# A change to a kernel

A Trainium2 kernel in raw Bass. Each change is traced through the code before it is run; then its result is given, and at the end why.

## The inputs

From the reference program:

~~~python
D_MODEL = 1024
BATCH = 1
SEQ = 512
DEPTH = 1
DEC_BATCH = 8
DEC_SEQ = 4
PAST_LEN = 4096
PAGE_SIZE = 128
ML_HEADS = 4
ML_DK = 128
ML_DV = 128
GLA_HEADS = 4
GLA_DK = 64
GLA_DV = 128
GLA_RANK = 16
GLA_TAU = 16.0
MIX_WIDTH = ML_HEADS * ML_DV + GLA_HEADS * GLA_DV
CHUNK = 64
N_MEM = 256
XA_HEADS = 4
XA_DH = D_MODEL // XA_HEADS
D_FF = 2816
EPS = 1e-6
IN_SIZES = (ML_HEADS * ML_DK, ML_HEADS * ML_DK, ML_HEADS * ML_DV, ML_HEADS, ML_HEADS, ML_HEADS * ML_DV,
            GLA_HEADS * GLA_DK, GLA_HEADS * GLA_DK, GLA_HEADS * GLA_DV, GLA_RANK, GLA_HEADS * GLA_DV)
D_IN = sum(IN_SIZES)
kernel_name = 'hymba_mlstm_gla_macaron_memxattn_step'
~~~

The reference program's inputs, by name, type and shape:

~~~text
x_prompt: float32 [1, 512, 1024]
x_sample: float32 [8, 4, 1024]
mem_prompt: float32 [1, 256, 1024]
cache_mem_k: float32 [1, 8, 256, 4, 256]
cache_mem_v: float32 [1, 8, 256, 4, 256]
state_mlstm_c: float32 [1, 8, 4, 128, 128]
state_mlstm_n: float32 [1, 8, 4, 128]
state_mlstm_m: float32 [1, 8, 4]
state_gla_s: float32 [1, 8, 4, 64, 128]
ffn1_norm_g: float32 [1, 1024]
ffn1_w_gate: float32 [1, 1024, 2816]
ffn1_w_up: float32 [1, 1024, 2816]
ffn1_w_down: float32 [1, 2816, 1024]
mix_norm_g: float32 [1, 1024]
w_in: float32 [1, 1024, 3608]
mlstm_b_i: float32 [1, 4]
mlstm_b_f: float32 [1, 4]
mlstm_out_g: float32 [1, 512]
gla_w_a2: float32 [1, 16, 256]
gla_b_a: float32 [1, 256]
gla_out_g: float32 [1, 512]
w_out: float32 [1, 1024, 1024]
xattn_norm_g: float32 [1, 1024]
mem_norm_g: float32 [1, 1024]
xattn_w_q: float32 [1, 1024, 1024]
xattn_w_k: float32 [1, 1024, 1024]
xattn_w_v: float32 [1, 1024, 1024]
xattn_w_o: float32 [1, 1024, 1024]
ffn2_norm_g: float32 [1, 1024]
ffn2_w_gate: float32 [1, 1024, 2816]
ffn2_w_up: float32 [1, 1024, 2816]
ffn2_w_down: float32 [1, 2816, 1024]
final_norm_g: float32 [1024]
~~~

## The kernel

This version passes the check below. Parts that the changes do not touch are left out, as marked.

~~~python
import concourse.bass as bass
from concourse import mybir
from contextlib import ExitStack
D = 1024
ND = D // 128
TP, B, TS = 512, 8, 4
NS = B * TS
T = TP + NS
HT = T // 2
FF = 2816
NF = FF // 128
H, DK, DV, GK = 4, 128, 128, 64
L = 128
NC = TP // L
MEM = 256
EPS = 1e-6
# ... lines 17 to 21 left out
C_ID, C_ONE, C_LEVEL, C_CAUSAL = 0, 128, 256, 256 + (LEVELS + 1) * 64
# ... lines 23 to 26 left out
G_FFN1, G_MIX, G_XA, G_MEM, G_FFN2, G_FIN, G_ML, G_GLA, G_BA, N_GAIN = 0, 8, 16, 24, 32, 40, 48, 52, 56, 58
LOG_EXP = "natural_log_exp_and_others"
# ... lines 29 to 31 left out
def build(nc, a, o):
    ctx = ExitStack()
    with ctx:
        sems = {}
        def sem(name):
            if name not in sems:
                sems[name] = ctx.enter_context(nc.semaphore(name))
            return sems[name]
        base = (nc.sbuf_base + 63) // 64 * 64
        AT_X = base
        AT_XN = AT_X + ND * T * 4
        AT_H = AT_XN + 2 * ND * T * 4
        AT_W = AT_H + 2 * NF * T * 4
        AT_MISC = AT_W + 8 * UNIT * 4
        END = AT_MISC + 32000
        def at(name, shape, offset, dt=F32):
            size = 4
            for n in shape[1:]:
                size *= n
            assert offset + size <= END, name
            return nc.alloc_sbuf_tensor_at(name, shape, dt, offset=offset), (offset + size + 31) // 32 * 32
# ... lines 53 to 57 left out
        h2_hi, p = at("h2_hi", [128, NF, T], AT_XN, F32R)
        h2_lo, p = at("h2_lo", [128, NF, T], p, F32R)
# ... lines 60 to 75 left out
        gains, p = at("gains", [128, N_GAIN], p)
        rinv, p = at("rinv", [128, T], p)
        acc, p = at("acc", [128, T], p)
        sq, sig, hf = [], [], []
        AT_SQ = p
# ... lines 81 to 110 left out
        z, p = at("z", [128, NZ, T], AT_H)
# ... lines 112 to 115 left out
        assert p <= AT_W
        lv_qk = []
        p = AT_H + NZ * T * 4
        for n in range(2):
            t_, p = at(f"lv_qk{n}", [128, 4, TP], p)
            lv_qk.append(t_)
        assert p <= AT_H + NZ * T * 4 + 8 * T * 4
        lv_e, p = at("lv_e", [128, 2, T], AT_SQ)
        lv_acc, p = at("lv_acc", [128, NC, H, 64], p)
        assert p <= AT_SQ + 6 * T * 4
# ... lines 126 to 144 left out
        assert p <= AT_H
# ... lines 146 to 152 left out
        y_raw, p = at("y_raw", [128, 2 * H, L], AT_SQ)
        assert p <= AT_SQ + 2 * T * 4
        y_tok, p = at("ym_tok", [128, 2 * H, L], AT_SQ + 3 * T * 4)
        assert p <= AT_SQ + 5 * T * 4
        p = AT_H + NZ * T * 4 + 8 * T * 4 + 2 * T * 4
# ... lines 158 to 161 left out
        gla_ring, p = at("gla_ring", [128, 2, B, DV], AT_H + (NZ + R_B) * T * 4)
        s_nrow, p = at("s_nrow", [NS, DK], p)
        assert p <= AT_H + (NZ + 10) * T * 4
        q_row, p = at("q_row", [128, H, T // 2], AT_H)
        assert p <= AT_H + Z_GQ * T * 4
        y_hi, _ = at("y_hi", [128, 2 * H, T], AT_H + Z_MK * T * 4, F32R)
        y_lo, _ = at("y_lo", [128, 2 * H, T], AT_H + Z_GV * T * 4, F32R)
        assert Z_MQ == Z_GV + H and Z_MV == Z_MK + H
        mem_hi, p = at("mem_hi", [128, ND, MEM], AT_H + Z_MO * T * 4, F32R)
        mem_lo, p = at("mem_lo", [128, ND, MEM], p, F32R)
        assert p <= AT_H + NZ * T * 4
        mem_nat, p = at("mem_nat", [128, 2, D], AT_H + Z_GQ * T * 4)
        assert p <= AT_H + Z_GV * T * 4
        mem_sq, p = at("mem_sq", [128, D], AT_H)
        assert p <= AT_H + Z_GQ * T * 4
        xq, after_xq = at("xq", [128, ND, T], AT_H + Z_MK * T * 4)
        mem_k_nat, p = at("mem_k_nat", [128, 2, D], AT_H)
        mem_v_nat, p = at("mem_v_nat", [128, 2, D], p)
        kv = [at("kv0", [128, 2, D], p)[0], at("kv1", [128, 2, D], after_xq)[0],
              at("kv2", [128, 2, D], after_xq + 2 * D * 4)[0], mem_k_nat]
        prob, p = at("prob", [128, H, MEM], p + 2 * D * 4)
        assert p <= AT_H + Z_MK * T * 4 and after_xq + 4 * D * 4 <= AT_H + NZ * T * 4
        kT = []
        p = AT_H + NZ * T * 4
# ... lines 186 to 188 left out
        probT, p = at("probT", [128, ND, 128], p)
        s_av = probT[:, 0:2, :].rearrange("p a b -> p (a b)")
        kv += [at("kv4", [128, 2, D], AT_H + NZ * T * 4)[0], at("kv5", [128, 2, D], AT_H + Z_MK * T * 4)[0],
               at("kv6", [128, 2, D], AT_H + Z_MK * T * 4 + 2 * D * 4)[0], mem_v_nat]
        K_BUF, V_BUF = (0, 1, 2, 3, 0, 1, 2, 3), (0, 4, 5, 6, 1, 2, 3, 7)
# ... lines 194 to 202 stand in the diff
        S_DIFF = [9 + 2 * n for n in range(LEVELS + 1)]
        S_QK = [k + 1 for k in S_DIFF]
        S_SCORES = [9] + [k + 2 for k in S_DIFF]
        S_SUM = S_SCORES[-1] + 1
        S_IN, S_OUT, S_ROWS = S_SUM + 1, S_SUM + 2, S_SUM + 3
        ident = const[:, C_ID:C_ID + 128]
        ones = const[:, C_ONE:C_ONE + 128]
# ... lines 210 to 217 left out
            q = 2 * (buf % 4)
            return ps[:, q:q + 2, 0:HT]
        def k_bank(n):
            return ps[:, 4 + n % 3, :].rearrange("p (k m) -> p k m", k=2)
        def set_of(tb):
# ... lines 223 to 228 stand in the diff
            return ps[:, q:q + 2, 0:2 * (DV + 1)].rearrange("p b (h x) -> p b h x", h=2)
        def halves(t2d):
            return t2d.rearrange("p (h t) -> p h t", h=2)
        B_N1 = 0
        U_UP1, B_UP1 = 0, 1
# ... lines 234 to 236 left out
        assert B_IN % 4 == 2
# ... lines 238 to 245 left out
        U_KV, B_KV = U_OUT + ND, (B_N3 + 1, B_N3 + 2, B_N3 + 5, B_N3 + 6)
        B_KT = (B_N3 + 3, B_N3 + 4)
        U_XQ, B_XQ = U_KV + 16, B_N3 + 7
        U_XO, B_XO = U_XQ + ND, B_XQ + ND
        B_N4 = B_XO + ND
        U_UP2, B_UP2 = U_XO + ND, B_N4 + 1
# ... lines 252 to 257 stand in the diff
        w_in, w_out = by_row(a["w_in"]), by_row(a["w_out"])
        wq, wo = by_row(a["xattn_w_q"]), by_row(a["xattn_w_o"])
        gate = [by_row(a["ffn1_w_gate"]), by_row(a["ffn2_w_gate"])]
        up = [by_row(a["ffn1_w_up"]), by_row(a["ffn2_w_up"])]
        down = [by_row(a["ffn1_w_down"]), by_row(a["ffn2_w_down"])]
        DN_K = [(0, 8), (8, 15), (15, 22)]
# ... lines 264 to 267 left out
        def _(sp):
            raw_ready = [sem(f"raw_ready{n}") for n in range(4)]
            lo_done = sem("lo_done")
            sp.dma_start(const[:, 0:C_LEVEL], a["consts"][:, 0:C_LEVEL]).then_inc(sem("const_in"), 16)
            for c in range(NC):
                sp.dma_start(xp_nat[:, c, :], a["x_prompt"][0, c * L:(c + 1) * L, :]).then_inc(sem(f"x_in{c}"), 16)
            def load(slot, src, free):
                if free is not None:
                    sp.wait_ge(lo_done, free)
                kts, cols = src.shape[1], src.shape[2]
                dst = raw[slot][:, 0:kts * cols].rearrange("p (k c) -> p k c", k=kts)
                sp.dma_start(dst, src).then_inc(raw_ready[slot], 16)
            def load_up(n, u0, first=0):
                for k in range(4 * first):
                    load(k, (gate, up)[k % 2][n][:, :, 128 * (k // 2):128 * (k // 2) + 128], None)
                with sp.Fori(0, NF // 2 - first) as i:
# ... lines 284 to 287 left out
            def load_down(n, u0):
                with sp.Fori(0, 2) as i:
                    for k in range(12):
                        lo, hi = DN_K[k % 3]
                        load((u0 + k) % 4, down[n][:, lo:hi, bass.ds(i * 512 + 128 * (k // 3), 128)],
                             i * 12 + (u0 + k - 3))
            def load_blocks(w, u0, bodies, col, step=512):
                with sp.Fori(0, bodies) as i:
# ... lines 296 to 300 left out
            sp.wait_ge(lo_done, U_IN + 1 - 3)
            gate_unit = raw[(U_IN + 1) % 4][:, :].rearrange("p (k c) -> p k c", k=8)
            sp.dma_start(gate_unit[:, :, 0:H], w_in[:, :, COL_MI:COL_MI + H]).then_inc(sem("gate_i_in"), 16)
            sp.wait_ge(sem("gate_i_in"), 16)
            sp.dma_start(gate_unit[:, :, 32:32 + H], w_in[:, :, COL_MF:COL_MF + H])\
# ... lines 306 to 309 left out
            load_blocks(w_out, U_OUT, 2, 0)
            for u in range(16):
                w, c, kt = (wk, wv)[u // 8], (u // 4) % 2, 2 * (u % 4)
                load((U_KV + u) % 4, w[:, kt:kt + 2, 512 * c:512 * c + 512], U_KV + u - 3)
            load_blocks(wq, U_XQ, 2, 0)
# ... lines 315 to 320 stand in the diff
            def link(ins):
                steps[0] += 1
                ins.then_inc(sem("pool_chain"), 1)
                pool.wait_ge(sem("pool_chain"), steps[0])
            pool.wait_ge(sem("x_in3"), 16)
# ... lines 326 to 332 left out
            pool.wait_ge(sem("evac"), B_IN)
            pool.memset(gla_a[64:128, :, :, 0:64], 0.0).then_inc(sem("zeros_set"), 1)
            pool.wait_ge(sem("zeros_set"), 1)
            pool.wait_ge(sem("norm_inv"), 2)
# ... lines 337 to 341 left out
            pool.wait_ge(sem("pe_unit"), U_IN + NZ)
# ... lines 343 to 364 left out
            pool.dma_start(o["mlstm_m_p"][0, 0].rearrange("(h a) -> h a", a=1), rows[:, R_M, TP - 1:TP])\
# ... lines 366 to 369 left out
            pool.dma_start(o["mlstm_m_s"][0].rearrange("b h -> h b"),
                           rows[:, R_M, TP + TS - 1:T:TS], allow_slow_non_contiguous=True)\
# ... lines 372 to 375 left out
            for n in range(6):
                pool.wait_ge(sem("evac"), B_UPD[n] + 1)
                for e in range(2):
                    seqs = slice(4 * (n % 2), 4 * (n % 2) + 4)
# ... lines 380 to 393 left out
            pool.wait_ge(sem("pe_unit"), U_OUT + ND)
            load_cache(a["cache_mem_k"], 0, K_BUF[0])
            pool.wait_ge(sem("evac"), B_KV[1] + 1)
            pool.dma_start(mem_k_out, mem_k_nat[:, :, :]).then_inc(sem("k_stored"), 16)
            pool.wait_ge(sem("pe_unit"), U_KV + 16)
            for b in (1, 2):
                load_cache(a["cache_mem_k"], b, K_BUF[b])
            pool.wait_ge(sem("evac"), B_KV[3] + 1)
# ... lines 402 to 412 left out
            for b in range(1, 4):
                load_cache(a["cache_mem_v"], b, V_BUF[b])
            for b in range(4, 7):
                pool.wait_ge(sem("kT_mm"), 4 * (b + 2))
                load_cache(a["cache_mem_v"], b, V_BUF[b])
# ... lines 418 to 429 stand in the diff
            pe_unit, evac = sem("pe_unit"), sem("evac")
            steps = [0]
            def link(ins):
                steps[0] += 1
                ins.then_inc(sem("act_chain"), 1)
                act.wait_ge(sem("act_chain"), steps[0])
            def split(u0, i=0, per=0):
                act.wait_ge(raw_ready[u0 % 4], 16 * (u0 // 4 + 1) + i * (4 * per))
                if u0 >= 2:
                    act.wait_ge(pe_unit, i * per + (u0 - 1))
                act.activation(w_hi[u0 % 2][:, :], raw[u0 % 4][:, :], ACT.Copy).then_inc(sem("hi_done"), 1)
            def square(r, src, ready, value, i=0, per=0):
                act.wait_ge(ready, value)
                if r >= 2:
                    act.wait_ge(sem("acc_done"), i * per + (r - 1))
                act.activation(sq[r % 2][:, :], src, ACT.Square).then_inc(sem("sq_done"), 1)
            def norm_inverse(g, buf):
                act.preload_act_table_set(LOG_EXP)
                act.wait_ge(sem("norm_mm"), g + 1)
                act.activation(halves(sig[0][:, :]), pair(buf), ACT.Ln, bias=EPS, scale=1.0 / D).then_inc(evac, 1)
                act.wait_ge(evac, buf + 1)
                act.activation(rinv[:, :], sig[0][:, :], ACT.Exp, scale=-0.5).then_inc(sem("norm_inv"), 1)
            def norm_hi(gain, d, ready, value):
                if value:
                    act.wait_ge(ready, value)
                dst = xn2_hi if gain == G_FFN2 else xn_hi
                act.activation(dst[:, d, :], x[:, d, :], ACT.Copy, scale=gains[:, gain + d:gain + d + 1])\
                   .then_inc(sem("xnh_done"), 1)
            act.dma_start(xs_nat[:, :], a["x_sample"].rearrange("b t d -> (b t) d")).then_inc(sem("xs_in"), 16)
            rows_of = [("ffn1_norm_g", G_FFN1, 8), ("mix_norm_g", G_MIX, 8), ("xattn_norm_g", G_XA, 8),
                       ("ffn2_norm_g", G_FFN2, 8), ("final_norm_g", G_FIN, 8),
# ... lines 461 to 465 left out
            act.preload_act_table_set(LOG_EXP)
# ... lines 467 to 470 left out
            for c in range(NC):
                act.wait_ge(sem("xT_mm"), c + 1)
                act.activation(x[:, 0:4, c * L:(c + 1) * L], ps[:, 2 * c, :].rearrange("p (d t) -> p d t", d=4), ACT.Copy)\
# ... lines 474 to 476 left out
            split(0)
# ... lines 478 to 481 left out
            split(1)
# ... lines 483 to 488 left out
            norm_inverse(0, B_N1)
            def ffn_up(n, u0, b0):
                act.preload_act_table(ACT.Sigmoid)
                with act.Fori(0, NF // 2) as i:
                    for k in range(4):
                        j = k // 2
                        if k % 2 == 0:
                            split(u0 + k + 2, i, 4)
                            act.wait_ge(evac, i * 4 + (b0 + k + 1))
                            act.activation(sig[j][:, :], sq[j][:, :], ACT.Sigmoid).then_inc(sem("sig_done"), 1)
                        else:
                            split(u0 + k + 2, i, 4)
                            act.wait_ge(evac, i * 4 + (b0 + k + 1))
                            act.activation((h_hi, h2_hi)[n][:, bass.ds(i * 2 + j, 1), :].rearrange("p a t -> p (a t)"),
                                           hf[j][:, :], ACT.Copy).then_inc(sem("hh_done"), 1)
            def block_done(d, b0, r0, gain):
                if gain is not None:
                    norm_hi(gain, d, evac, b0 + d + 1)
                square(r0 + d, x[:, d, :], evac, b0 + d + 1)
            def ffn_down(u0, b0, r0, gain):
                for k in range(24):
                    if k == 23 and gain is not None:
                        split(u0 + k + 2)
                    if k % 3 == 2:
                        block_done(k // 3, b0, r0, gain)
                    if k < (23 if gain is not None else 22):
                        split(u0 + k + 2)
# ... lines 516 to 540 left out
            def kv_evac(n):
                act.wait_ge(pe_unit, U_KV + 4 * n + 4)
                dst, q = (mem_k_nat, mem_v_nat)[n // 2], 2 * (B_KV[n] % 4)
                cols = slice(512 * (n % 2), 512 * (n % 2) + 512)
                act.activation(dst[:, 0, cols], ps[:, q, :], ACT.Copy, scale=mem_r[:, 0, 0:1])
                act.activation(dst[:, 1, cols], ps[:, q + 1, :], ACT.Copy, scale=mem_r[:, 0, 1:2]).then_inc(evac, 1)
            def mem_kT_evac(n):
                q = 2 * (B_KT[n] % 4)
                act.wait_ge(sem("mem_kT_mm"), n + 1)
                act.activation(kT[0][:, 4 * n:4 * n + 4, :], ps[:, q:q + 2, :].rearrange("p b (k m) -> p (b k) m", k=2),
                               ACT.Copy).then_inc(evac, 1)
# ... lines 552 to 554 left out
            def level_exp(n):
                act.wait_ge(sem("lv_diff"), n)
                link(act.activation(lv_e[:, :, :], lv_e[:, :, :], ACT.Abs))
                act.activation(lv_e[:, :, :], lv_e[:, :, :], ACT.Exp, scale=-1.0 / TAU).then_inc(sem("lv_exp"), 1)
# ... lines 559 to 562 left out
            for k in range(NZ):
                split(U_IN + k + 2)
                if k == S_DECAY:
# ... lines 566 to 568 left out
                    act.activation(lv_e[:, :, :], lv_e[:, :, :], ACT.Ln, bias=1.0).then_inc(sem("log_decay"), 1)
                if k in S_DIFF:
                    level_exp(S_DIFF.index(k) + 1)
                if k == S_SUM:
                    act.wait_ge(sem("lv_qk"), LEVELS + 1)
                    act.activation(lv_e[:, :, :], decay[:, :, :], ACT.Exp, scale=1.0 / TAU).then_inc(sem("in_exp"), 1)
                if k == S_IN:
                    act.wait_ge(sem("in_diff"), 1)
                    act.activation(lv_e[:, :, :], lv_e[:, :, :], ACT.Exp, scale=1.0 / TAU).then_inc(sem("in_exp"), 1)
                if k == S_IN:
# ... lines 579 to 581 left out
                    act.activation(rows[:, R_T, :], rows[:, R_T, :], ACT.Ln, bias=1.0).then_inc(sem("log_rows"), 1)
# ... lines 583 to 597 left out
            def weights_exp(c):
                act.wait_ge(sem("w_arg"), c + 1)
                act.activation(ew[:, :, :], ew[:, :, :], ACT.Exp).then_inc(sem("w_exp"), 1)
            def key_tokens(c):
# ... lines 602 to 604 left out
                for h in range(H):
                    ins = act.activation(kw_tok[:, h, :], ps[:, 4, h * DK:(h + 1) * DK], ACT.Copy,
                                         scale=cols[:, c, 1, h:h + 1])
                ins.then_inc(sem("kw_done"), 1)
            def value_tokens(c):
                act.wait_ge(sem("v_mm"), c + 1)
                act.activation(v_tok, by_head(5), ACT.Copy).then_inc(sem("v_done"), 1)
# ... lines 612 to 615 left out
                act.activation(gv_tok[:, :, :], by_head(7), ACT.Copy).then_inc(sem("gv_done"), 1)
# ... lines 617 to 625 left out
            def chunk_scales(c):
                act.wait_ge(sem("ssr_done"), c + 1)
                link(act.activation(rstd[:, :], ss8[:, :], ACT.Ln, bias=EPS, scale=1.0 / DV))
                act.activation(rstd[:, :], rstd[:, :], ACT.Exp, scale=-0.5).then_inc(sem("rstd_done"), 1)
                act.wait_ge(sem("rstd_done"), c + 1)
                for h in range(H):
                    ins = act.activation(y_tok[:, H + h, :], ps[:, 2, h * DV:(h + 1) * DV], ACT.Copy,
                                         scale=rstd[:, H + h:H + h + 1])
                ins.then_inc(sem("y_gla"), 1)
            def chunk_hi(c):
                act.wait_ge(sem("y_gated"), 2 * c + 2)
                act.activation(y_hi[:, :, c * L:(c + 1) * L], y_raw[:, :, :], ACT.Copy).then_inc(sem("ym_hi"), 1)
            def sample_copies():
                act.wait_ge(sem("tok_mm"), 1)
                act.activation(v_s[:, 0:DV], ps[:, 6, 128:256], ACT.Copy).then_inc(sem("v_done"), 1)
                act.activation(gv_s, ps[:, 6, 384:512], ACT.Copy).then_inc(sem("gv_done"), 1)
                for r in range(2):
                    ins = act.activation(gk_s[:, 64 * r:64 * r + 64], ps[:, 6, 256 + 64 * r:320 + 64 * r], ACT.Copy,
                                         scale=of_half[:, r:r + 1])
                ins.then_inc(sem("gk_done"), 1)
                act.wait_ge(sem("w_arg"), NC + 1)
                act.activation(ew_s, ew_s, ACT.Exp).then_inc(sem("w_exp"), 1)
                act.wait_ge(sem("cols_made"), 2)
                act.activation(kw_s, ps[:, 6, 0:DK], ACT.Copy, scale=scol[:, 3:4]).then_inc(sem("kw_done"), 1)
# ... lines 650 to 667 left out
            link(act.activation(rstd[:, 0:2], ss8[:, 0:2], ACT.Ln, bias=EPS, scale=1.0 / DV))
            act.activation(rstd[:, 0:2], rstd[:, 0:2], ACT.Exp, scale=-0.5).then_inc(sem("rstd_done"), 1)
            act.wait_ge(sem("rstd_done"), NC + 1)
            act.activation(y_tok[:, 1, :], ps[:, 4, 0:DV], ACT.Copy, scale=rstd[:, 1:2]).then_inc(sem("y_gla"), 1)
            act.wait_ge(sem("y_gated"), 2 * NC + 1)
            act.activation(y_hi[:, :, TP:T], ys, ACT.Copy).then_inc(sem("ym_hi"), 1)
            residual(U_OUT, OUT_BUF, 8, None, beside_w_out)
            for u in range(16):
                if u == 2:
                    norm_inverse(2, B_N3)
                if u < 13:
                    split(U_KV + u + 2)
# ... lines 680 to 683 left out
                if u >= 13:
                    split(U_KV + u + 2)
# ... lines 686 to 692 left out
            with act.Fori(0, 2) as i:
                for k in range(4):
                    split(U_XQ + k + 2, i, 4)
            def exp_rows(n_mx, heads, scores, dst):
                for h in range(heads):
                    ins = act.activation(dst(h), scores(h), ACT.Exp, bias=xmx[:, h:h + 1], scale=1.0 / 16,
                                         accum_out=xmx[:, 4 + h:5 + h])
                ins.then_inc(sem("x_exp"), 1)
            def sample_k(b):
                for part in (0, 2):
# ... lines 703 to 705 left out
                    act.activation(kT[1 + b % 2][:, 2 * part:2 * part + 2, :], k_bank(4 * b + part), ACT.Copy)\
# ... lines 707 to 713 left out
            def prompt_out(tb):
                act.wait_ge(sem("av_mm"), tb + 1)
                q = set_of(tb)
                act.activation(xn_hi[:, :, tb * 128:tb * 128 + 128],
                               ps[:, q:q + 2, :].rearrange("p b (k t) -> p (b k) t", k=4), ACT.Copy)\
# ... lines 719 to 737 left out
            prompt_out(3)
            act.wait_ge(sem("pT_mm"), NC + 2)
            act.activation(xn_hi[:, :, TP:T].rearrange("p (h d) t -> p h d t", h=H),
                           ps[:, 6, 0:256].rearrange("p (d h t) -> p h d t", d=2, h=H), ACT.Copy)\
               .then_inc(sem("av_hi"), 1)
# ... lines 743 to 756 stand in the diff
            steps = [0]
            def link(ins):
                steps[0] += 1
                ins.then_inc(sem("dve_chain"), 1)
                dve.wait_ge(sem("dve_chain"), steps[0])
            def split(u0, i=0, per=0):
                dve.wait_ge(sem("hi_done"), i * per + (u0 + 1))
                dve.tensor_tensor(w_lo[u0 % 2][:, :], raw[u0 % 4][:, :], w_hi[u0 % 2][:, :].bitcast(F32),
                                  ALU.subtract).then_inc(sem("lo_done"), 1)
            def add_square(r):
                dve.wait_ge(sem("sq_done"), r + 1)
                if r % ND == 0:
                    dve.wait_ge(sem("norm_inv"), r // ND + 1)
                    dve.tensor_copy(acc[:, :], sq[r % 2][:, :]).then_inc(sem("acc_done"), 1)
                else:
                    dve.wait_ge(sem("acc_done"), r)
                    dve.tensor_tensor(acc[:, :], acc[:, :], sq[r % 2][:, :], ALU.add).then_inc(sem("acc_done"), 1)
            def norm_lo(g, gain, d):
                hi, lo = (xn2_hi, xn2_lo) if gain == G_FFN2 else (xn_hi, xn_lo)
                dve.wait_ge(sem("xnh_done"), 8 * g + d + 1)
                dve.scalar_tensor_tensor(out=lo[:, d, :], in0=x[:, d, :], scalar=gains[:, gain + d:gain + d + 1],
                                         in1=hi[:, d, :].bitcast(F32), op0=ALU.mult, op1=ALU.subtract)\
                   .then_inc(sem("xnl_done"), 1)
            link(dve.memset(acc[:, TP:T], 0.0))
            for c in range(NC):
                if c == 3:
                    dve.wait_ge(sem("gain_mm"), 1)
                    dve.tensor_copy(gains[:, :], ps[:, 0, 256:256 + N_GAIN])
                    dve.tensor_copy(x[:, :, TP:T], ps[:, 0, 0:ND * NS].rearrange("p (d t) -> p d t", d=ND))\
# ... lines 786 to 789 left out
            split(0)
            for d in range(5):
                norm_lo(0, G_FFN1, d)
            split(1)
            for d in range(5, ND):
                norm_lo(0, G_FFN1, d)
            for c in range(NC + 1):
                n = L if c < NC else NS
                dve.wait_ge(sem("act_chain"), c + 1)
                dve.tensor_scalar(acc[0:n, c * L:c * L + n], ident[0:n, 0:n], x_ss[0:n, c:c + 1], None, ALU.mult)\
                   .then_inc(sem("ss_diag"), 1)
            dve.wait_ge(sem("norm_inv"), 1)
            def ffn_up(n, u0, b0):
                p0 = NF * n
                with dve.Fori(0, NF // 2) as i:
                    for k in range(4):
                        j = k // 2
                        if k % 2 == 0:
                            dve.wait_ge(pe_unit, i * 4 + (u0 + k + 1))
                            dve.tensor_tensor(halves(sq[j][:, :]), pair(b0 + k), halves(rinv[:, :]), ALU.mult)\
                               .then_inc(evac, 1)
                            split(u0 + k + 2, i, 4)
                        else:
                            dve.wait_ge(sem("sig_done"), i * 2 + (p0 + j + 1))
                            dve.tensor_tensor(sq[j][:, :], sq[j][:, :], rinv[:, :], ALU.mult)\
# ... lines 815 to 819 left out
                            dve.wait_ge(pe_unit, i * 4 + (u0 + k + 1))
                            dve.tensor_tensor(halves(hf[j][:, :]), pair(b0 + k), halves(sig[j][:, :]), ALU.mult)\
                               .then_inc(evac, 1)
                            split(u0 + k + 2, i, 4)
                            dve.wait_ge(sem("hh_done"), i * 2 + (p0 + j + 1))
                            fb = bass.ds(i * 2 + j, 1)
                            dve.tensor_tensor((h_lo, h2_lo)[n][:, fb, :].rearrange("p a t -> p (a t)"), hf[j][:, :],
                                              (h_hi, h2_hi)[n][:, fb, :].bitcast(F32).rearrange("p a t -> p (a t)"),
                                              ALU.subtract).then_inc(sem("hl_done"), 1)
            def add_block(d, buf, scale):
                dve.scalar_tensor_tensor(out=halves(x[:, d, :].rearrange("p a t -> p (a t)")), in0=pair(buf),
                                         scalar=scale, in1=halves(x[:, d, :].rearrange("p a t -> p (a t)")),
                                         op0=ALU.mult, op1=ALU.add).then_inc(evac, 1)
            def block_lo(d, r0, g, gain):
                if gain is not None:
                    norm_lo(g, gain, d)
                add_square(r0 + d)
            def ffn_down(u0, b0, r0, g, gain):
                for k in range(24):
                    if k % 3 == 2:
                        d = k // 3
                        dve.wait_ge(pe_unit, u0 + k + 1)
                        add_block(slice(d, d + 1), b0 + d, 0.5)
                        if k == 23 and gain is not None:
                            split(u0 + k + 2)
                        block_lo(d, r0, g, gain)
                    if k < (23 if gain is not None else 22):
                        split(u0 + k + 2)
            def residual(u0, bufs, r0, g, gain, beside):
                for k in range(ND):
                    dve.wait_ge(pe_unit, u0 + k + 1)
# ... lines 851 to 870 left out
            dve.wait_ge(sem("norm_inv"), 2)
# ... lines 872 to 884 left out
            def level_diff(n):
# ... lines 886 to 888 left out
                if half <= 16:
                    dst = lv_e[:, :, :].rearrange("p f t -> p (f t)").rearrange("p (b t) -> p b t", t=2 * half)
# ... lines 891 to 893 left out
                else:
                    dst = lv_e[:, :, 0:TP].rearrange("p f (b t) -> p f b t", t=2 * half)
# ... lines 896 to 990 left out
            for k in range(NZ):
                dve.wait_ge(pe_unit, U_IN + k + 1)
# ... lines 993 to 1127 left out
            def sample_stats():
# ... lines 1129 to 1135 left out
                dve.tensor_tensor(q_in_s, ps[:, 7, 128:128 + H * NS].rearrange("p (h t) -> p h t", h=H),
                                  z[:, Z_MQ:Z_MQ + H, TP:T], ALU.mult).then_inc(sem("q_in_done"), 1)
# ... lines 1138 to 1244 left out
            dve.wait_ge(sem("norm_inv"), 3)
            dve.wait_ge(evac, B_XQ)
            for k in range(ND):
                dve.wait_ge(pe_unit, U_XQ + k + 1)
                dve.tensor_tensor(halves(xq[:, k, :]), pair(B_XQ + k), halves(rinv[:, :]), ALU.mult).then_inc(evac, 1)
# ... lines 1250 to 1287 left out
            for b in range(B):
                ins = dve.tensor_copy(q_pad[:, :, b, TS * b:TS * b + TS], xq[:, :, TP + TS * b:TP + TS * b + TS])
# ... lines 1290 to 1332 left out
            dve.wait_ge(sem("av_hi"), NC + 1)
            dve.tensor_tensor(xn_lo[:, :, TP:T].rearrange("p (h d) t -> p h d t", h=H),
                              ps[:, 6, 0:256].rearrange("p (d h t) -> p h d t", d=2, h=H),
                              xn_hi[:, :, TP:T].rearrange("p (h d) t -> p h d t", h=H).bitcast(F32), ALU.subtract)\
               .then_inc(sem("av_lo"), 1)
# ... lines 1338 to 1348 stand in the diff
            def mm(out, lhsT, rhs, start=True, stop=True):
                return pe.matmul(out, lhsT, rhs, start=start, stop=stop)
            pe.wait_ge(sem("const_in"), 16)
            for c in range(NC):
                if c == 3:
# ... lines 1354 to 1361 left out
                for d in range(ND):
                    ins = pe.transpose(ps[:, 2 * c + d // 4, 128 * (d % 4):128 * (d % 4) + 128],
                                       xp_nat[:, c, d * 128:d * 128 + 128], ident)
                ins.then_inc(sem("xT_mm"), 1)
            def norm(g, buf):
                if g == 0:
                    pe.wait_ge(sem("ss_diag"), NC + 1)
                else:
                    pe.wait_ge(sem("acc_done"), 8 * g)
                if buf >= 4:
                    pe.wait_ge(evac, buf - 3)
                mm(pair(buf)[:, 0, :], ones, acc[:, 0:HT])
                mm(pair(buf)[:, 1, :], ones, acc[:, HT:T]).then_inc(sem("norm_mm"), 1)
            def unit(u, buf, hi, lo, k0, nk, first, last, only=None, made=None, base_=0, half_=None):
                for j in (range(nk) if only is None else (only,)):
                    wh = w_hi[u % 2][:, 128 * j:128 * j + 128]
                    wl = w_lo[u % 2][:, 128 * j:128 * j + 128]
                    for n, (w, m) in enumerate(((wh, hi), (wl, hi), (wh, lo))):
                        if made is not None and n in (0, 2):
                            pe.wait_ge(made[n // 2], base_ + j + 1)
                        for half in (range(2) if half_ is None else (half_,)):
                            ins = mm(ps[:, 2 * (buf % 4) + half, 0:HT], w, m[:, k0 + j, half * HT:(half + 1) * HT],
                                     first and j == 0 and n == 0, last and j == nk - 1 and n == 2)
                if (only is None or only == nk - 1) and half_ != 0:
                    ins.then_inc(pe_unit, 1)
            LAG, NORM_AT = 5, 6
            XN_MADE = (sem("xnh_done"), sem("xnl_done"))
            def first_two(u0, b0, hi, lo, made, base_, g=None):
                norm_at = ND + 1 if g == 0 else NORM_AT
                pe.wait_ge(lo_done, u0 + 1)
                if b0 > 3:
                    pe.wait_ge(evac, b0 - 3)
                for d in range(ND + LAG):
                    if d == norm_at and g is not None:
                        norm(g, b0 - 1)
                    if d < ND:
                        unit(u0, b0, hi, lo, 0, 8, True, True, d, made, base_)
                    if d == LAG:
                        pe.wait_ge(lo_done, u0 + 2)
                        if b0 > 2:
                            pe.wait_ge(evac, b0 - 2)
                    if d >= LAG:
                        unit(u0 + 1, b0 + 1, hi, lo, 0, 8, True, True, d - LAG)
            def step(u, b, hi, lo, i=0):
                pe.wait_ge(lo_done, i * 4 + (u + 1))
                pe.wait_ge(evac, i * 4 + (b - 3))
                unit(u, b, hi, lo, 0, 8, True, True)
            def blocks(u0, b0, bodies, hi, lo, made=None, base_=0, g=None):
                if made is not None:
                    first_two(u0, b0, hi, lo, made, base_, g)
                    for k in (2, 3):
                        step(u0 + k, b0 + k, hi, lo)
                    bodies, u0, b0 = bodies - 1, u0 + 4, b0 + 4
# ... lines 1415 to 1423 stand in the diff
                        lo, hi = DN_K[k % 3]
# ... lines 1425 to 1430 stand in the diff
            def decay_product():
                pe.wait_ge(evac, B_IN + Z_GV)
                pe.wait_ge(sem("small_in"), 16 * 6)
                for n in range(2):
                    for half in range(2):
                        ins = mm(ps[:, 4 + 2 * n + half, 0:HT], a2w[:, 128 * n:128 * n + 128],
                                 z[0:RANK, Z_GA, half * HT:(half + 1) * HT])
                for h in range(H):
                    rr, id32 = slice(NS * h, NS * h + NS), const[0:NS, 0:NS]
                    mm(ps[rr, 4, 320:320 + NS + B], id32, const[0:NS, C_SCAUSAL:C_SCAUSAL + NS + B])
                    for n in range(3):
                        ins = mm(ps[rr, 4, 320 + B + NS * (n + 1):320 + B + NS * (n + 2)], id32,
                                 const[0:NS, C_LEVEL + 64 * n:C_LEVEL + 64 * n + NS])
                ins.then_inc(sem("a2_mm"), 1)
            def level_scores(n):
# ... lines 1446 to 1454 left out
                for c in range(NC):
                    for pr in range(2):
                        at_ = (c * 2 + pr) * 64
                        for j in range(2 if n <= LEVELS else 1):
                            for r in range(2):
                                rr = slice(64 * r, 64 * r + 64)
                                bank = 4 + 2 * (n % 2) + r
                                tt = slice(c * L + 64 * j, c * L + 64 * j + 64)
                                if n <= LEVELS:
                                    ins = mm(ps[64 * j:64 * j + 64, bank, at_:at_ + 64], k_[rr, pr, tt],
                                             q_[rr, pr, tt])
                                else:
                                    ins = mm(ps[0:64, bank, at_:at_ + 64], k_[rr, pr, tt],
                                             q_[rr, pr, c * L + 64:c * L + 128])
                if n == LEVELS + 1:
                    pe.wait_ge(sem("lv_masked"), n)
                    for m in range(3):
                        for h in range(H):
                            rr, pr = slice(64 * (h % 2), 64 * (h % 2) + 64), h // 2
                            k_ = s_lv[rr, m - 1, 1, pr, :] if m else z[rr, Z_GK + pr, TP:T]
                            q_ = s_lv[rr, m - 1, 0, pr, :] if m else z[rr, Z_GQ + pr, TP:T]
                            ins = mm(ps[NS * h:NS * h + NS, 4, NS * m:NS * m + NS], k_, q_)
                ins.then_inc(sem("lv_mm"), 1)
            for k in range(2, NZ):
                pe.wait_ge(lo_done, U_IN + k + 1)
                pe.wait_ge(evac, B_IN + k - (3 if k < Z_GV else 1))
                unit(U_IN + k, B_IN + k if k < Z_GV else k % 2, xn_hi, xn_lo, 0, 8, True, True)
# ... lines 1482 to 1485 left out
                if k == S_ROWS + 1:
# ... lines 1487 to 1492 left out
                    for h in range(H):
                        ins = mm(ps[:, 6, 64 + NC * h:64 + NC * (h + 1)], sel[:, h, :], rows[:, R_WI, L - 1:TP:L])
                    ins.then_inc(sem("cols_mm"), 1)
            def spread(bank, r, tt, n):
                for h in range(H):
                    ins = mm(ps[:, bank, h * n:h * n + n], sel[:, h, :], rows[:, r, tt])
                return ins
            def to_tokens(bank, zb, blocks_, tt, n):
                for h in range(blocks_):
                    ins = pe.transpose(ps[0:n, bank, h * 128:h * 128 + 128], z[:, zb + h, tt], ident)
                return ins
            def weights(c):
                tt = slice(c * L, (c + 1) * L)
# ... lines 1506 to 1529 left out
            def outputs(c):
# ... lines 1531 to 1535 left out
                for h in range(H):
                    dst = sums(0)[:, h // 2, h % 2, :]
# ... lines 1538 to 1544 left out
                for h in range(H):
                    dst = ps[:, 2, h * DV:(h + 1) * DV]
# ... lines 1547 to 1585 left out
            def sample_heads():
# ... lines 1587 to 1613 left out
                mm(ps[:, 6, 0:H * B], kw_s, own_head[:, :]).then_inc(sem("n_mm"), 1)
# ... lines 1615 to 1645 left out
            def out_half(k, half):
                pe.wait_ge(lo_done, U_OUT + k + 1)
# ... lines 1648 to 1679 left out
            for u in range(16):
                buf = B_KV[u // 4]
                pe.wait_ge(lo_done, U_KV + u + 1)
                if u % 4 == 0:
                    pe.wait_ge(evac, buf - 3)
                for kt in range(2):
                    k = 2 * (u % 4) + kt
                    cols = slice(512 * kt, 512 * kt + 512)
                    for mb in range(2):
                        dst, toks = ps[:, 2 * (buf % 4) + mb, :], slice(128 * mb, 128 * mb + 128)
# ... lines 1690 to 1692 left out
                ins.then_inc(pe_unit, 1)
# ... lines 1694 to 1722 left out
            def sample_scores(b):
# ... lines 1724 to 1726 left out
                for dd in range(2):
                    for h in range(H):
                        ins = mm(ps[32 * h:32 * h + 32, 7, 0:MEM], q_pad[:, 2 * h + dd, b, :],
                                 kT[1 + b % 2][:, 2 * h + dd, :], b == 0 and dd == 0, b == B - 1 and dd == 1)
                ins.then_inc(sem("ssc_mm"), 1)
            def prompt_scores(tb):
# ... lines 1733 to 1735 left out
                for h in range(H):
                    for dd in range(2):
                        ins = mm(ps[:, q + h // 2, MEM * (h % 2):MEM * (h % 2) + MEM],
                                 xq[:, 2 * h + dd, tb * 128:tb * 128 + 128], kT[0][:, 2 * h + dd, :], dd == 0, dd == 1)
                ins.then_inc(sem("sc_mm"), 1)
            def prompt_pT(tb):
                q = set_of(tb)
                pe.wait_ge(sem("p_ready"), tb + 1)
                for k in range(ND):
                    ins = pe.transpose(ps[:, q + k // 4, 128 * (k % 4):128 * (k % 4) + 128],
                                       prob[:, k // 2, 128 * (k % 2):128 * (k % 2) + 128], ident)
                ins.then_inc(sem("pT_mm"), 1)
            def prompt_av(tb):
                q = set_of(tb)
                pe.wait_ge(sem("pT_copied"), tb + 1)
                for k in range(ND):
                    for mb in range(2):
                        ins = mm(ps[:, q + k // 4, 128 * (k % 4):128 * (k % 4) + 128],
# ... lines 1754 to 1786 left out
            for mb in range(2):
                ins = pe.transpose(ps[:, 4, 128 * mb:128 * mb + 128], prob[:, 0, 128 * mb:128 * mb + 128], ident)
            ins.then_inc(sem("pT_mm"), 1)
            pe.wait_ge(sem("pT_copied"), NC + 1)
            for b in range(B):
                buf = V_BUF[b]
                pe.wait_ge(sem(f"kv_in{buf}"), 16 * (K_BUF.count(buf) + V_BUF[:b + 1].count(buf)))
                for mb in range(2):
                    for h in range(H):
                        ins = mm(ps[32 * h:32 * h + 32, 5, 0:256], q_pad[:, H * mb + h, b, :],
# ... lines 1797 to 1799 left out
            for dd in range(2):
                ins = pe.transpose(ps[:, 6, 128 * dd:128 * dd + 128], s_av[:, 128 * dd:128 * dd + 128], ident)
            ins.then_inc(sem("pT_mm"), 1)
            pe.wait_ge(lo_done, U_XO + 1)
            for half in range(2):
                pe.wait_ge(sem("av_lo"), NC - 1 if half == 0 else NC + 1)
                unit(U_XO, B_XO, xn_hi, xn_lo, 0, 8, True, True, half_=half)
            for k in range(1, 4):
                pe.wait_ge(lo_done, U_XO + k + 1)
# ... lines 1809 to 1827 stand in the diff
        "xattn_norm_g", "mem_norm_g", "xattn_w_q", "xattn_w_k", "xattn_w_v", "xattn_w_o", "ffn2_norm_g",
        "ffn2_w_gate", "ffn2_w_up", "ffn2_w_down", "final_norm_g"]
_OUTS = [("y_prompt", (1, TP, D)), ("y_sample", (B, TS, D)), ("mem_k", (1, 1, MEM, H, D // H)),
         ("mem_v", (1, 1, MEM, H, D // H)), ("mlstm_c_p", (1, 1, H, DK, DV)), ("mlstm_n_p", (1, 1, H, DK)),
         ("mlstm_m_p", (1, 1, H)), ("gla_s_p", (1, 1, H, GK, DV)), ("mlstm_c_s", (1, B, H, DK, DV)),
         ("mlstm_n_s", (1, B, H, DK)), ("mlstm_m_s", (1, B, H)), ("gla_s_s", (1, B, H, GK, DV))]
def _constants(np):
# ... lines 1835 to 1848 left out
    c[:, C_RESTART:C_RESTART + T] = np.where(t < TP, t % L != 0, t % TS != 0)
# ... lines 1850 to 1873 left out
~~~

## The check

Each version is built for the chip and then run in the instruction-level simulator with its race detector on. The run must end, and the outputs must be finite and agree with the reference within bounds. A version can fail by a data race, a semaphore race, a deadlock, NaN or inf, wrong values, a read of memory that it has not written, or a refusal by the build. The simulator fills memory that was never written with NaN and refuses most reads of bytes that still belong to an earlier tile.

## Change 1, to the kernel above

~~~diff
--- before.py
+++ after.py
@@ -194,9 +194,12 @@
         q_pad, _ = at("q_pad", [128, ND, B, 32], AT_SQ)
         xmx, p = at("xmx", [128, 4 * H], p)
         assert p <= AT_W
-        yf, p = at("yf", [128, ND, T], AT_H)
-        yf_tok, p = at("yf_tok", [128, NC + 1, D], p)
+        yf, p = at("yf", [128, ND, T], AT_W - 2 * ND * T * 4)
+        yf_tok, p = at("yf_tok", [128, NC, D], p)
         assert p <= AT_W
+        yf_s, p = at("yf_s", [NS, D], AT_SQ + T * 4)
+        assert p <= AT_SQ + 3 * T * 4
+        y_r, p = at("y_r", [128, 2, NC + 1], AT_SQ + 4 * T * 4)
         ps = ctx.enter_context(nc.psum_tensor("ps", [128, 8, 512], F32))
         gg_sig = [sq[0], sig[0], sq[1], sig[1]]
         S_DECAY = 7
@@ -223,6 +226,8 @@
             return 2 * ((tb + 1) % 2)
         def head(j):
             return z[:, Z_MQ + j, :] if j < H else z[:, Z_GV + j - H, :]
+        def y_set(c):
+            return 2 * ((B_DN2 + ND + c) % 4)
         def by_head(bank, n=L):
             return ps[:, bank, 0:H * n].rearrange("p (h t) -> p h t", h=H)
         def sums(q):
@@ -252,6 +257,7 @@
         U_DN2, B_DN2 = U_UP2 + 2 * NF, B_UP2 + 2 * NF
         B_N5 = B_DN2 + ND
         U_END = U_DN2 + 3 * ND
+        Y_SS = 2 * ((B_DN2 + ND - 1) % 4)
         def by_row(w):
             return w[0].rearrange("(kt p) c -> p kt c", p=128)
         wk, wv = by_row(a["xattn_w_k"]), by_row(a["xattn_w_v"])
@@ -315,6 +321,14 @@
             load_blocks(wo, U_XO, 2, 0)
             load_up(1, U_UP2)
             load_down(1, U_DN2)
+            for c in range(NC):
+                sp.wait_ge(sem("y_act"), c + 1)
+                sp.wait_ge(sem("y_dve"), c + 1)
+                sp.dma_start(o["y_prompt"][0, c * L:(c + 1) * L, :], yf_tok[:, c, :]).then_inc(sem("y_out"), 16)
+            sp.wait_ge(sem("y_act"), NC + 1)
+            sp.wait_ge(sem("y_dve"), NC + 1)
+            sp.dma_start(o["y_sample"].rearrange("b t d -> (b t) d"), yf_s[:, :]).then_inc(sem("y_out"), 16)
+            sp.wait_ge(sem("y_out"), 16 * (NC + 1))
         @block.gpsimd
         def _(pool):
             steps = [0]
@@ -418,12 +432,6 @@
             pool.wait_ge(sem("av_mm"), NC)
             pool.wait_ge(sem("v_stored"), 16)
             load_cache(a["cache_mem_v"], 7, V_BUF[7])
-            for c in range(NC):
-                pool.wait_ge(sem("y_copied"), c + 1)
-                pool.dma_start(o["y_prompt"][0, c * L:(c + 1) * L, :], yf_tok[:, c, :]).then_inc(sem("y_out"), 16)
-            pool.wait_ge(sem("y_copied"), NC + 1)
-            pool.dma_start(o["y_sample"].rearrange("b t d -> (b t) d"), yf_tok[0:NS, NC, :]).then_inc(sem("y_out"), 16)
-            pool.wait_ge(sem("y_out"), 16 * (NC + 1))
         @block.scalar
         def _(act):
             raw_ready = [sem(f"raw_ready{n}") for n in range(4)]
@@ -743,14 +751,26 @@
             residual(U_XO, range(B_XO, B_XO + ND), 16, G_FFN2, lambda k: None)
             norm_inverse(3, B_N4)
             ffn_up(1, U_UP2, B_UP2)
-            ffn_down(U_DN2, B_DN2, 24, None)
-            norm_inverse(4, B_N5)
+            act.preload_act_table_set(LOG_EXP)
+            for k in range(24):
+                if k % 3 == 2:
+                    d = k // 3
+                    square(24 + d, x[:, d, :], evac, B_DN2 + d + 1)
+                if k < 22:
+                    split(U_DN2 + k + 2)
+            def final_rows(c):
+                n = L if c < NC else NS
+                return n, (yf_tok[:, c, :] if c < NC else yf_s[:, :]), y_set(c)
+            act.wait_ge(sem("ss_mm"), 1)
+            act.activation(y_r[:, 0, :], ps[:, Y_SS, 0:NC + 1], ACT.Ln, bias=EPS, scale=1.0 / D).then_inc(sem("y_ln"), 1)
+            act.wait_ge(sem("y_ln"), 1)
+            act.activation(y_r[:, 1, :], y_r[:, 0, :], ACT.Exp, scale=-0.5).then_inc(sem("y_inv"), 1)
+            act.wait_ge(sem("y_inv"), 1)
             for c in range(NC + 1):
-                n = L if c < NC else NS
+                n, dst, q = final_rows(c)
                 act.wait_ge(sem("yT_mm"), c + 1)
-                q = 2 * (c % 4)
-                act.activation(yf_tok[0:n, c, :].rearrange("p (b f) -> p b f", b=2), ps[0:n, q:q + 2, :], ACT.Copy)\
-                   .then_inc(sem("y_copied"), 1)
+                act.activation(dst[0:n, 0:512], ps[0:n, q, :], ACT.Copy, scale=y_r[0:n, 1, c:c + 1])\
+                   .then_inc(sem("y_act"), 1)
         @block.vector
         def _(dve):
             pe_unit, evac = sem("pe_unit"), sem("evac")
@@ -1338,11 +1358,26 @@
             residual(U_XO, range(B_XO, B_XO + ND), 16, 3, G_FFN2, lambda k: None)
             dve.wait_ge(sem("norm_inv"), 4)
             ffn_up(1, U_UP2, B_UP2)
-            ffn_down(U_DN2, B_DN2, 24, 4, None)
-            dve.wait_ge(sem("norm_inv"), 5)
-            for d in range(ND):
-                dve.scalar_tensor_tensor(out=yf[:, d, :], in0=x[:, d, :], scalar=gains[:, G_FIN + d:G_FIN + d + 1],
-                                         in1=rinv[:, :], op0=ALU.mult, op1=ALU.mult).then_inc(sem("yf_done"), 1)
+            def final_gain(d):
+                dve.tensor_scalar(yf[:, d, :], x[:, d, :], gains[:, G_FIN + d:G_FIN + d + 1], None, ALU.mult)\
+                   .then_inc(sem("yf_done"), 1)
+            for k in range(24):
+                if k % 3 == 2:
+                    d = k // 3
+                    dve.wait_ge(pe_unit, U_DN2 + k + 1)
+                    add_block(slice(d, d + 1), B_DN2 + d, 0.5)
+                    dve.wait_ge(evac, B_DN2 + d + 1)
+                    final_gain(d)
+                    add_square(24 + d)
+                if k < 22:
+                    split(U_DN2 + k + 2)
+            dve.wait_ge(sem("y_inv"), 1)
+            for c in range(NC + 1):
+                n, q = L if c < NC else NS, y_set(c)
+                dst = yf_tok[:, c, :] if c < NC else yf_s[:, :]
+                dve.wait_ge(sem("yT_mm"), c + 1)
+                dve.tensor_scalar(dst[0:n, 512:1024], ps[0:n, q + 1, :], y_r[0:n, 1, c:c + 1], None, ALU.mult)\
+                   .then_inc(sem("y_dve"), 1)
         @block.tensor
         def _(pe):
             pe_unit, evac, lo_done = sem("pe_unit"), sem("evac"), sem("lo_done")
@@ -1415,9 +1450,9 @@
                 with pe.Fori(0, bodies) as i:
                     for k in range(4):
                         step(u0 + k, b0 + k, hi, lo, i)
-            def ffn_down(n, u0, b0):
-                with pe.Fori(0, 2) as i:
-                    for k in range(12):
+            def ffn_down(n, u0, b0, but_last=False):
+                def body(i, ks):
+                    for k in ks:
                         pe.wait_ge(lo_done, i * 12 + (u0 + k + 1))
                         if k % 3 == 0:
                             pe.wait_ge(evac, i * 4 + (b0 + k // 3 - 3))
@@ -1425,6 +1460,12 @@
                         if k < 3:
                             pe.wait_ge(sem("hl_done"), NF * n + hi)
                         unit(u0 + k, b0 + k // 3, (h_hi, h2_hi)[n], (h_lo, h2_lo)[n], lo, hi - lo, k % 3 == 0, k % 3 == 2)
+                if but_last:
+                    body(0, range(12))
+                    body(1, range(9))
+                else:
+                    with pe.Fori(0, 2) as i:
+                        body(i, range(12))
             blocks(U_UP1, B_UP1, NF // 2, xn_hi, xn_lo, XN_MADE, 0, 0)
             ffn_down(0, U_DN1, B_DN1)
             first_two(U_IN, B_IN, xn_hi, xn_lo, XN_MADE, 8, 1)
@@ -1809,19 +1850,37 @@
                 unit(U_XO + k, B_XO + k, xn_hi, xn_lo, 0, 8, True, True)
             blocks(U_XO + 4, B_XO + 4, 1, xn_hi, xn_lo)
             blocks(U_UP2, B_UP2, NF // 2, xn2_hi, xn2_lo, XN_MADE, 24, 3)
-            ffn_down(1, U_DN2, B_DN2)
-            norm(4, B_N5)
-            pe.wait_ge(evac, B_N5 + 1)
+            def final_transposes(c, blocks_):
+                n = L if c < NC else NS
+                for d in blocks_:
+                    pe.wait_ge(sem("yf_done"), d + 1)
+                    ins = pe.transpose(ps[0:n, y_set(c) + d // 4, 128 * (d % 4):128 * (d % 4) + 128],
+                                       yf[:, d, c * L:c * L + n], ident)
+                return ins
+            ffn_down(1, U_DN2, B_DN2, True)
+            for k in range(3):
+                if k == 1:
+                    pe.wait_ge(evac, B_DN2 + ND - 1)
+                if k:
+                    for c in (0, 1, 2)[2 * k - 2:2 * k]:
+                        final_transposes(c, range(ND - 1))
+                lo, hi = DN_K[k]
+                u = U_DN2 + 21 + k
+                pe.wait_ge(lo_done, u + 1)
+                unit(u, B_DN2 + ND - 1, h2_hi, h2_lo, lo, hi - lo, k == 0, k == 2)
+            for c in range(NC - 1):
+                final_transposes(c, (ND - 1,)).then_inc(sem("yT_mm"), 1)
+            pe.wait_ge(sem("acc_done"), 32)
+            pe.wait_ge(evac, B_DN2 + ND)
             for c in range(NC + 1):
                 n = L if c < NC else NS
-                if c == 4:
-                    pe.wait_ge(sem("y_copied"), 1)
-                for d in range(ND):
-                    if c == 0:
-                        pe.wait_ge(sem("yf_done"), d + 1)
-                    ins = pe.transpose(ps[0:n, 2 * (c % 4) + d // 4, 128 * (d % 4):128 * (d % 4) + 128],
-                                       yf[:, d, c * L:c * L + n], ident)
-                ins.then_inc(sem("yT_mm"), 1)
+                ins = mm(ps[0:n, Y_SS, c:c + 1], acc[:, c * L:c * L + n], ones[:, 0:1])
+            ins.then_inc(sem("ss_mm"), 1)
+            pe.wait_ge(sem("y_ln"), 1)
+            final_transposes(NC - 1, range(ND)).then_inc(sem("yT_mm"), 1)
+            pe.wait_ge(sem("y_act"), 1)
+            pe.wait_ge(sem("y_dve"), 1)
+            final_transposes(NC, range(ND)).then_inc(sem("yT_mm"), 1)
 _INS = ["x_prompt", "x_sample", "mem_prompt", "cache_mem_k", "cache_mem_v", "state_mlstm_c", "state_mlstm_n",
         "state_mlstm_m", "state_gla_s", "ffn1_norm_g", "ffn1_w_gate", "ffn1_w_up", "ffn1_w_down", "mix_norm_g",
         "w_in", "mlstm_b_i", "mlstm_b_f", "mlstm_out_g", "gla_w_a2", "gla_b_a", "gla_out_g", "w_out",
~~~

### Trace

1. Hunks in order.
- Layout: `yf` moves to `AT_W - 2 * ND * T * 4`, `yf_tok` shrinks to NC rows, `yf_s` goes to `AT_SQ + T * 4`, and `y_r` `[128, 2, NC + 1]` goes to `AT_SQ + 4 * T * 4`.
- `y_set(c)` and `Y_SS` choose PSUM bank pairs.
- SP now issues the y DMAs, on `y_act` and `y_dve`. The Pool stores are removed.
- ACT: the last down loop is inlined, then Ln and Exp on `y_r`, then scaled copies of half the columns.
- DVE: final gain inside the down loop, then the other half of the columns.
- PE: `ffn_down` gains `but_last`. The last block is interleaved with transposes, followed by a `ss_mm` matmul group.

2. Bytes. T = 544, so a T row is 2176 bytes and ND rows are 17408. `h2_hi` and `h2_lo` take 95744 bytes from AT_XN, and AT_H is AT_XN + 34816, so they end at AT_H + 60928. AT_W is AT_H + 95744, so `yf` starts at AT_H + 60928, exactly behind `h2_lo`. `yf` takes 17408 and `yf_tok` 16384, leaving 1024 below AT_W. `yf_s` ends at AT_SQ + 6272, against the assert's 6528. `y_r` is 40 bytes. The space fits.

3. Does `yf` destroy a live operand? The declaration of `xn2_hi` is left out. Any operand of the up matmuls is finished once DVE passes `dve.wait_ge(pe_unit, U_DN2 + k + 1)` with k = 2, because MATMULs complete in order. That closes the first write of `yf`, and later `yf_tok`.

4. Do `yf_s` and `y_r` meet a live square buffer? The order of sq, sig and hf is left out. `gg_sig = [sq[0], sig[0], sq[1], sig[1]]`, together with `y_raw` in slots 0-1 and `y_tok` in slots 3-4, is consistent with sq0, sig0, hf0, sq1, sig1, hf1. In that order slots 1-2 and 4 are idle during the down phase. Besides, the first `y_r` write follows `ss_mm`, which follows `acc_done` 32, so every square has already been consumed.

5. Banks. Let r = B_DN2 % 4. Blocks 4, 5, 6, 7 use pairs r, r+1, r+2, r+3. `y_set(0..3)` gives r, r+1, r+2, r+3, `y_set(4)` gives r, and `Y_SS` is the first bank of r+3.

6. Last block, k = 0: it overwrites pair r+3, last held by block 3, with only `pe.wait_ge(lo_done, u + 1)`, value U_DN2+22. Is block 3 evacuated? That increment comes from DVE's split at k = 19. DVE earlier passed `dve.wait_ge(evac, B_DN2 + d + 1)` with d = 3. The chain is explicit, so the reuse is ordered.

7. k = 1: `evac` at least B_DN2+7 means blocks 0-6 are out. c = 0 and 1 are transposed into pairs r and r+1. At k = 2, c = 2 goes into r+2. Each waits `yf_done` up to 7, produced at DVE k = 20. The open accumulation is in pair r+3, so clearing bits in the other banks does not reach it.

8. Cycle? DVE k = 20 needs pe_unit U_DN2+21, and PE has issued it. Its `add_square(30)` needs `sq_done` 31, and ACT needs `evac` B_DN2+7 for that. Split U_DN2+22 then needs pe_unit U_DN2+21. Split U_DN2+23 needs pe_unit U_DN2+22, given by unit k = 0. PE k = 2 waits `lo_done` U_DN2+24 from DVE k = 21. Finally k = 23 needs pe_unit U_DN2+24. There is no cycle.

9. `body(0, range(12))` and `body(1, range(9))`: at i = 1, k = 8, the unit indexes are u0+8 and b0+2, while the Fori form also passed `u0 + k, b0 + k // 3` without i. Adding 12 units keeps u%2, and adding 4 buffers keeps buf%4, so parity and bank are right. The explicit last block uses U_DN2+21+k and B_DN2+7, which agrees.

10. Tail: the c = 0..2, d = 7 transposes wait `yf_done` 8. The sums wait `acc_done` 32 and `evac` B_DN2+8, so pair r+3 is free. c = 3 writes pair r+3 after `y_ln`, when the Ln has read it. c = 4 reuses pair r after `y_act` 1 and `y_dve` 1. ACT reads bank q and DVE bank q+1, so no bank is shared.

11. Semaphores: `evac` loses the B_N5 increment and its only printed wait together. `norm_inv` 5 and `norm_mm` 5 go with their waits. SP waits for both halves of each row, and `y_out` is awaited only at its full total of 80.

12. What does the Ln read? `ps[:, Y_SS, 0:NC + 1]` covers 128 partitions and 5 columns. The writes are `mm(ps[0:n, Y_SS, c:c + 1], ...)`. For c = 0..3, n = 128. For c = 4, n = NS = 32. Column 4 on partitions 32..127 is therefore not written by this group. What stands there? The last down block wrote `ps[:, 2 * (buf % 4) + half, 0:HT]` in the same bank, so column 4 holds the down projection of token 4 for 96 features. The Trainium skill's PSUM page says a start flag clears bits, not data, so those numbers remain.

13. It is written memory, so this is not an uninitialised read. The values are raw signed projection sums, not sums of squares. Ln receives value/1024 + 1e-6, and any value below about -0.001 makes it negative. Among 96 signed projection values, some such entries are practically certain. Ln of a negative is NaN, stored in `y_r[32:128, 0, 4]`.

14. Where does the NaN go? `y_r[:, 1, :]` takes Exp over all partitions and also holds NaN. The c = 4 copies read only `y_r[0:n, 1, c:c + 1]` with n = 32, so no output receives it. The outputs stay right: gain, transpose, then the per-token scale gives the same normalisation. The fault is thus a NaN on the way, in two ACT results.

15. Other operands: ACT Copy with a `[n, 1]` scale and DVE `tensor_scalar` from PSUM to SBUF are legal. The `[n, 1]` matmul uses fp32 `acc` and `ones`, as `norm` does. Same-engine reads are guarded by `y_ln` and `y_inv`. The SP DMAs do not touch PSUM.

16. Weighing: ordering, banks, space and counts close. The one defect is the full-partition Ln over a column filled on 32 partitions only, met on every schedule. The check names NaN or inf as a failure. Whether it looks at intermediate results or only at outputs decides between E and a pass. The forecast is a stop at the Ln into `y_r`, with a pass as the remaining alternative.

Verdict before the run: it produces NaN or inf (chance of passing: 40 in 100).

### Result

The version produced NaN or inf.

~~~text
NonfiniteError: dt.float32@ps_set+1024:[[4096, 128], [1, 5]]_acted has 55 nan elements, 8.59375%
~~~

## Trying a fix

Steps 12 and 13 found it. The message's [[4096, 128], [1, 5]] is the Ln operand `ps[:, Y_SS, 0:NC + 1]`; its 640 elements times 8.59375% give 55, within column 4's 96 unsummed partitions. Both Ln and Exp must cover that column on NS partitions only.

~~~diff
--- before.py
+++ after.py
@@ -763,7 +763,11 @@
                 return n, (yf_tok[:, c, :] if c < NC else yf_s[:, :]), y_set(c)
             act.wait_ge(sem("ss_mm"), 1)
-            act.activation(y_r[:, 0, :], ps[:, Y_SS, 0:NC + 1], ACT.Ln, bias=EPS, scale=1.0 / D).then_inc(sem("y_ln"), 1)
+            act.activation(y_r[:, 0, 0:NC], ps[:, Y_SS, 0:NC], ACT.Ln, bias=EPS, scale=1.0 / D)
+            act.activation(y_r[0:NS, 0, NC:NC + 1], ps[0:NS, Y_SS, NC:NC + 1], ACT.Ln, bias=EPS, scale=1.0 / D)\
+               .then_inc(sem("y_ln"), 1)
             act.wait_ge(sem("y_ln"), 1)
-            act.activation(y_r[:, 1, :], y_r[:, 0, :], ACT.Exp, scale=-0.5).then_inc(sem("y_inv"), 1)
+            act.activation(y_r[:, 1, 0:NC], y_r[:, 0, 0:NC], ACT.Exp, scale=-0.5)
+            act.activation(y_r[0:NS, 1, NC:NC + 1], y_r[0:NS, 0, NC:NC + 1], ACT.Exp, scale=-0.5)\
+               .then_inc(sem("y_inv"), 1)
             act.wait_ge(sem("y_inv"), 1)
             for c in range(NC + 1):
~~~

Every element that Ln now reads is a sum of squares from the `ss_mm` group, and Exp reads only what Ln wrote. The final copies use no other part of `y_r`. Each pair signals once, on its second instruction, as `kv_evac` does, so all counts stay. The remaining risk is a second fault in the tail, behind the early stop: a bank handover or bytes whose declarations are left out. The trace closes those orders, so a pass is likely. Chance of passing: 88 in 100.

The patched version passed the check.

The run confirms that narrowing Ln and Exp removes the NaN and that no further fault stops the check; the patched version was not run on a chip. It cures the fault: the NaN is no longer computed. It costs two more ACT instructions and gives up no part of the change. No run tested the Exp hunk alone. "must" is too strong: filling column 4's other 96 partitions would serve too.

## Why change 1 failed

By the PSUM page of the Trainium skill, a start flag clears bits, not data, so a row that no matmul of the group writes keeps its old value. The simulator rejects a NaN in an activation's result, though no output depends on it: only the Exp into `y_r` would read it.

Before the change, `norm` protected these lines: its matmuls with `ones` filled every column that `norm_inverse` reads, on all 128 partitions. Only the checker objects to this NaN, which by step 14 reaches no output; the failing version was not run on a chip.

The trace in hindsight. The forecast before the run was right, by the right cause, with a chance of passing of 40 in 100. Steps 12 and 13 decided it.

Step 11 is false in "its only printed wait". Two waits used the B_N5 count: `pe.wait_ge(evac, B_N5 + 1)` and, inside `norm_inverse`, `act.wait_ge(evac, buf + 1)`. Both go, so the conclusion stands.

Step 4 rested partly on a guessed buffer order, though it also named the `acc_done` chain.

The result settles the doubt of step 16: the check looks at intermediate values. The trace named no second fault, and the patched version's clean run agrees with its closed steps in the simulator only.

To carry over. When a change lets one activation read a PSUM block over all partitions, check that each column was filled on all of them. A column written for only 32 rows keeps older matmul data, and Ln turns its negative values into NaN even where no output depends on the result.
